# A change to a kernel

A Trainium2 kernel in raw Bass. Each change is traced through the code before it is run; then its result is given, and at the end why.

## The inputs

From the reference program:

~~~python
D_MODEL = 1024
BATCH = 1
SEQ = 512
DEPTH = 1
SSD_HEADDIM = 64
SSD_HEADS = 24
SSD_INNER = SSD_HEADS * SSD_HEADDIM
SSD_GROUPS = 4
SSD_STATE = 128
SSD_CONV = 5
SSD_CHUNK = 128
SSD_BC = 2 * SSD_GROUPS * SSD_STATE
XBC_DIM = SSD_INNER + SSD_BC
S5_GROUP = 16
S5_WIDTH = 768
S5_GROUPS = S5_WIDTH // S5_GROUP
S5_STATE = 64
N_BRANCHES = 2
IN_COLS = SSD_INNER + XBC_DIM + 2 * SSD_HEADS + S5_WIDTH + N_BRANCHES * D_MODEL
SPLITS = (SSD_INNER, SSD_INNER + XBC_DIM, SSD_INNER + XBC_DIM + 2 * SSD_HEADS,
          SSD_INNER + XBC_DIM + 2 * SSD_HEADS + S5_WIDTH)
N_EXPERTS = 16
EXPERT_FF = 2816
CAPACITY_FACTOR = 2
DEEPNORM_ALPHA = (2.0 * DEPTH) ** 0.25
DEEPNORM_BETA = (8.0 * DEPTH) ** -0.25
LN_EPS = 1e-5
RMS_EPS = 1e-5
F32 = jnp.float32
kernel_name = "hybrid_ssd_s5_ec_moe_deepnorm"
~~~

The reference program's inputs, by name, type and shape:

~~~text
x: float32 [1, 512, 1024]
w_in: float32 [1, 1024, 6960]
conv_w: float32 [1, 5, 2560]
conv_b: float32 [1, 2560]
ssd_a_log_f: float32 [1, 24]
ssd_a_log_b: float32 [1, 24]
ssd_dt_bias_f: float32 [1, 24]
ssd_dt_bias_b: float32 [1, 24]
ssd_d: float32 [1, 24]
ssd_norm_g: float32 [1, 1536]
w_out_ssd: float32 [1, 1536, 1024]
s5_a_re_f: float32 [1, 48, 64]
s5_a_im_f: float32 [1, 48, 64]
s5_log_step_f: float32 [1, 48]
s5_a_re_b: float32 [1, 48, 64]
s5_a_im_b: float32 [1, 48, 64]
s5_log_step_b: float32 [1, 48]
s5_b_re: float32 [1, 48, 64, 16]
s5_b_im: float32 [1, 48, 64, 16]
s5_c_re: float32 [1, 48, 16, 64]
s5_c_im: float32 [1, 48, 16, 64]
s5_d: float32 [1, 768]
w_glu_a: float32 [1, 768, 1024]
w_glu_b: float32 [1, 768, 1024]
w_o: float32 [1, 1024, 1024]
ln1_g: float32 [1, 1024]
ln1_b: float32 [1, 1024]
w_router: float32 [1, 1024, 16]
w_e1: float32 [1, 16, 1024, 2816]
w_e3: float32 [1, 16, 1024, 2816]
w_e2: float32 [1, 16, 2816, 1024]
ln2_g: float32 [1, 1024]
ln2_b: float32 [1, 1024]
~~~

## The kernel

This version passes the check below. Parts that the changes do not touch are left out, as marked.

~~~python
from contextlib import ExitStack
import numpy as np
import concourse.bass as bass
from concourse import mybir
F32 = mybir.dt.float32
ALU = mybir.AluOpType
ACT = mybir.ActivationFunctionType
AX = mybir.AxisListType
P = 128
D_MODEL, SEQ = 1024, 512
KT = D_MODEL // P
TT = SEQ // P
HEADS, HEADDIM, GROUPS = 24, 64, 4
HG = HEADS // GROUPS
GI = HG * HEADDIM
INNER = HEADS * HEADDIM
XBC = INNER + 2 * GROUPS * P
CONV = 5
S5_W, S5_K, S5_P = 768, 16, 64
S5_G = S5_W // S5_K
GP = S5_G // 2
T = 4
NC = SEQ // T
PARAMS = 24
QB = 4
NQ = GP // QB
# ... lines 27 to 35 left out
HALF_FF = FF // 2
BANKS = [(512 * i, min(512, HALF_FF - 512 * i)) for i in range(3)]
RUN = (4, 4, 11)
ROW_WORDS = (FF, FF, D_MODEL)
# ... lines 40 to 49 left out
class Space:
    def __init__(self, arena, at, end):
        self.arena, self.at, self.end = arena, at, end
    def take(self, *shape, parts=P):
        n = int(np.prod(shape))
        v = self.arena[0:parts, self.at:self.at + n]
        self.at += n
        assert self.at <= self.end, (self.at, self.end)
        if len(shape) > 1:
            names = "abcdef"[:len(shape)]
            v = v.rearrange(f"p ({' '.join(names)}) -> p {' '.join(names)}", **dict(zip(names, shape)))
        return v
# ... lines 62 to 99 left out
def ring_places(sizes, start, end, aside):
    at, places, behind = start, [], []
    for u, n in enumerate(sizes):
# ... lines 103 to 106 left out
        if at + n > end:
            at = start
# ... lines 109 to 112 left out
def encoder(nc, A, out):
    SL = weight_slices()
    PIECES = expert_pieces()
    piece_size = [(r1 - r0) * ROW_WORDS[w] for x, w, j, r0, r1 in PIECES]
    piece_of = {(x, w, j, r): i for i, (x, w, j, r0, r1) in enumerate(PIECES) for r in range(r0, r1)}
    FIRST_GATE = 4
    FIRST_XBC = FIRST_GATE + 4
    FIRST_Z = FIRST_XBC + XBC // 512
    GATES = 4 * TT
    EARLY = 2
    FILLS = GATES + 4
    fills_before = [EARLY + 3 * q for q in range(NQ)] + [FILLS]
    fill_bank = lambda t: (4, 7)[(t - EARLY) % 3 % 2]
    FIRST_MIX = FIRST_Z + GROUPS
    NW = 2
# ... lines 128 to 134 left out
    with ExitStack() as ctx:
        WORDS = 57040
        arena = ctx.enter_context(nc.sbuf_tensor("arena", [P, WORDS], F32))
        ps = ctx.enter_context(nc.psum_tensor("ps", [P, 8, 512], F32))
        def sem(name):
            return ctx.enter_context(nc.semaphore(name))
# ... lines 141 to 154 left out
        wring = Space(arena, W0, WORDS).take(NW, KT, 512)
        R = Space(arena, C0, W0)
        xT = R.take(KT, SEQ)
        router_words = 2 * KT * EXPERTS + 2 * EXPERTS
        top = W0 - router_words - S5_W // P * SEQ - INNER // P * SEQ
# ... lines 160 to 165 left out
        S = Space(arena, R.at, s5_end)
        x_nat = S.take(TT, D_MODEL)
        vbd = x_nat.rearrange("p a b -> p (a b)").rearrange("p (n g d r c) -> p n g d r c", n=2, g=QB, d=2, r=2)
        U = S.take(GP, NC)
        M = S.take(GP, P)
        vc = S.take(2, QB, 2, 2, (T + 1) * S5_K)
        wc = S.take(QB, 2, 2, T * S5_K)
        wbd = S.take(QB, 2, 2, P)
        wT = S.take(2, 4, P)
        bbar = S.take(2, 2, GP, S5_K)
        c_map = S.take(2, GP, S5_K)
        bpad = S.take(QB, 2, 2, 2 * S5_K)
        par = S.take(2, 3, GP)
        small = S.take(31, 2, GP)
        pt = S.take(2, 2, 2, GP, T + 1)
        toep = S.take(QB, 2 * T - 1, S5_K, parts=2 * S5_K)
        eye2, d_diag, d_col = S.take(S5_K, parts=32), S.take(GP, S5_K, parts=32), S.take(GP, parts=32)
        LEVELS = 7
        rot = S.take(2, LEVELS, 2, GP)
        pool_tmp = S.take(2, QB * NC)
        fine, coarse = S.take(2, 2 * GP, FINE), S.take(2, 2 * GP, NC // FINE)
        cos_t, sin_t = S.take(2, QB, NC), S.take(2, QB, NC)
        zr, zi, t1, t2 = (S.take(QB, NC) for _ in range(4))
        E = Space(arena, S.at, s5_end)
        b_raw, c_nat = E.take(2, GP, S5_K), E.take(GP // 8, 2, P)
        par_raw = E.take(6, P, parts=GP)
        ls_raw = E.take(2, 2, parts=GP)
        vec_a, vec_b, vec_d = E.take(P, parts=120), E.take(P, parts=INNER // P + 2 * KT), E.take(2 * S5_K, parts=GP)
# ... lines 194 to 197 left out
        xraw0 = S.take(4, SEQ + CONV - 1)
        toep_raw = S.take(512, parts=2 * S5_K)
        ang, ang_half = y5[:, 0:LEVELS * 2 * GP], gstage[:, 0:LEVELS * 2 * GP]
        Z_AHEAD = 2
        S = Space(arena, R.at, top)
# ... lines 203 to 208 stand in the diff
        st = S.take(2, 2, TT - 1, GI)
        xw = S.take(2, GI)
        ty = S.take(5, GI)
        rms = S.take(2, 4)
        S2 = Space(arena, S.at, top)
        xraw = S2.take(4, SEQ + CONV - 1)
        cacc = S2.take(4, SEQ)
        xc = S2.take(4, SEQ)
        S = Space(arena, S.at, top)
        dmat, emat, gmat = S.take(2, HG, P), S.take(HG, P), S.take(2, HG, P)
        S = Space(arena, S2.at - 4 * SEQ, top)
        diff_f, diff_b = S.take(HG, P), S.take(HG, P)
        bc_prod = S.take(SEQ)
        cum_rows = S.take(2, 2, HG, P)
        state_bank = (2, 3)
        S = Space(arena, late_at, top)
        small_at = S.at
        mix = S.take(TT, D_MODEL)
        mixT = S.take(2, KT, P)
        mix_end = S.at
        aside_at = S.at
# ... lines 230 to 234 left out
        ring_at = S.at
# ... lines 236 to 240 left out
        HALF, GK, OK = SEQ // 2, 3, 6
        S = Space(arena, ring_at + 11640, top)
# ... lines 243 to 246 left out
        with_sixth = S.take(2, HALF)
        with_fifth, one = flat_rest(mixT, "p a k t -> p (a k t)"), flat_rest(lnrow, "p a d -> p (a d)")
        rhs_out += [lnrow.rearrange("p a d -> p (a d)")[:, 0:OK * HALF].rearrange("p (k t) -> p k t", k=OK),
# ... lines 250 to 256 stand in the diff
        def factors(m):
            y, nk, w = (yT, OK, [wring[:, (mix_slice(m) + j) % NW, 0:OK] for j in range(2)]) if m % 3 == 2 else (
                ysT, GK, [wring[:, mix_slice(m) % NW, GK * j:GK * j + GK] for j in range(2)])
            a = [[y[:, nk * k:nk * k + nk, HALF * r:HALF * r + HALF] for k in range(2)] for r in range(2)]
            b = [[w[k][:, :, HALF * q:HALF * q + HALF] for q in range(2)] for k in range(2)]
            return a, b
        P1, P5, P6, P7, P2, P3, P4 = range(7)
        def product(m, x):
# ... lines 265 to 270 stand in the diff
            return 0 if c == TT - 1 and j else 1
        o_bank = ((3, 4), (6, 7))
        acc = x_res
        S = Space(arena, small_at, mix_end)
        slot_no = S.take(CAP)
        aff, slotv = S.take(TT, EXPERTS), S.take(TT, EXPERTS)
        S3 = Space(arena, S.at, small_at + D_MODEL)
        selgT = Space(arena, S.at, small_at + D_MODEL).take(TT, P)
# ... lines 279 to 285 left out
        S = Space(arena, S3.at, mix_end)
        over = S.take(TT, 2, EXPERTS)
        hid_at = S.at
# ... lines 289 to 299 left out
        v_ready w_ready rot_angle rot_sin rot_ready gate_ps gate_copied g_stored sg_loaded bd_ready in_ready
        toep_ps toep_copied toep_built toep_stored toep_loaded wT_ps wT_copied F_ps par_ready conv_tap sel_built
        tab_ready X_ready y5_ps y5_copied y5_stored yT5_loaded ysT_ready terms_ready quarter_sums one_copied dve_step act_step
        pool_step m_cleared maps_cleared xbc_ps xbc_raw conv_done silu_done nat_ps nat_copied z_ps z_silu
# ... lines 304 to 312 left out
        slice_loaded = [sem(f"slice_loaded_{i}") for i in range(NW)]
# ... lines 314 to 329 left out
        def _(sp):
            for c in range(TT):
                sp.dma_start(x_nat[:, c], A["x"][0][P * c:P * c + P]).then_inc(x_loaded[c], 16)
            def released(i):
                if i < FIRST_GATE:
                    return (s.u_ps, U_SLICES[i + 1]) if i < 3 else (s.dt_ps, 1)
# ... lines 336 to 342 stand in the diff
                    return s.mix_ps, TT
                half, j = divmod(i - FIRST_MIX, 4)
                m = 3 * half + min(j, 2)
                if j == 2:
                    return s.mix_ps, mix_at(m, 4)
                sp.wait_ge(s.terms_ready, terms_at(m, 4))
                return s.mix_ps, mix_at(m, 6)
            def slices(i0, i1):
                for i in range(i0, i1):
                    name, k0, nk, c0, w = SL[i]
                    if i >= NW:
                        sp.wait_ge(*released(i - NW))
                    src = w_rows[name].rearrange("(k p) n -> p k n", p=P)[:, k0:k0 + nk, c0:c0 + w]
                    sp.dma_start(wring[:, i % NW, 0:nk, 0:w], src).then_inc(slice_loaded[i % NW], 16)
            def toeplitz_blocks(q):
# ... lines 358 to 361 left out
                for b in range(2):
                    for t in range(T):
                        r0 = b * T * S5_K + t * S5_K
                        src = toep_dram.rearrange("(g b j) w -> b j g w", b=2, j=S5_K)[
                            b, :, QB * q:QB * q + QB, (T - 1 - t) * S5_K:(2 * T - 1 - t) * S5_K]
                        sp.dma_start(M[r0:r0 + S5_K, QB * q:QB * q + QB, b * T * S5_K:(b + 1) * T * S5_K], src).then_inc(s.toep_loaded, 16)
            def y_to_dram(q):
                sp.wait_ge(s.y5_copied, q + 1)
                for b in range(2):
                    for t in range(T):
                        r0 = b * T * S5_K + t * S5_K
# ... lines 373 to 393 left out
            sp.wait_ge(s.y5_stored, 16 * 2 * T * NQ)
# ... lines 395 to 411 left out
            for half in range(2):
                for j in range(2):
                    sp.dma_start(sg[:, half, j], g_dram[2 * half + j]).then_inc(s.sg_loaded, 16)
# ... lines 415 to 422 left out
            def load(i):
                x, w, j, r0, r1 = PIECES[i]
                n_ = RUN[w]
                src = w_e[w][x][P * n_ * j:P * n_ * (j + 1)].rearrange("(p k) d -> p k d", k=n_)[:, r0:r1].rearrange("p k d -> p (k d)")
                sp.dma_start(arena[:, piece_place[i]:piece_place[i] + piece_size[i]], src).then_inc(piece_loaded[i % LANDINGS], 16)
# ... lines 428 to 481 left out
        def _(pool):
# ... lines 483 to 523 left out
            def tables(q, d):
                gs = slice(GP * d + QB * q, GP * d + QB * q + QB)
                if q >= 1:
                    pool.wait_ge(s.X_ready, 2 * (q - 1) + d + 1)
# ... lines 528 to 538 left out
            for q in range(NQ):
                for d in range(2):
                    if d == 1 and q + 1 < NQ:
# ... lines 542 to 544 left out
                for q_ in ([1] if q == 0 else []) + ([q + 2] if q + 2 < NQ else []):
                    state_maps(pool, n, [maps_tmp[:, i, :] for i in range(4)], q_)
            def weighted_x(g, j):
                for d, c in ((0, j), (1, TT - 1 - j)):
# ... lines 549 to 552 left out
                    pool.tensor_tensor(xw[:, d].rearrange("p (h w) -> p h w", h=HG),
                                       xs[:, c, GI * g:GI * g + GI].rearrange("p (h w) -> p h w", h=HG),
                                       last(w_end[:, c, h0:h0 + HG], HEADDIM), ALU.mult).then_inc(s.xw_ready, 1)
            def differences(i):
# ... lines 557 to 561 left out
                pool.tensor_tensor(diff_f, cum_rows[:, i % 2, 0], last(cum[:, 0, c, h], P), ALU.subtract)
                pool.tensor_tensor(diff_b, cum_rows[:, i % 2, 1], last(cum[:, 1, c, h], P), ALU.subtract).then_inc(s.diff_ready, 1)
                if c == 0:
                    pool.wait_ge(s.silu_done, 17 + g)
# ... lines 566 to 571 stand in the diff
            weighted_x(0, 0)
            differences(1)
            weighted_x(0, 1)
# ... lines 575 to 586 left out
            for k in range(S5_W // P):
                pool.tensor_copy(ysT[:, k, :].rearrange("p (c s) -> p c s", s=T),
                                 ty5[:, k, :].rearrange("p (s c) -> p c s", s=T)).then_inc(s.ysT_ready, 1)
# ... lines 590 to 600 left out
        def _(act):
            n = Steps(act, s.act_step)
            def f(out, in_, func, **kw):
                return act.activation(out, in_, func, **kw)
            for d, side in enumerate("fb"):
# ... lines 606 to 634 left out
            for c in range(S5_W // P):
                act.wait_ge(s.u_ps, c + 1)
                f(uT[:, c, :].rearrange("p (s c) -> p c s", s=T), ps[:, c % 2, :].rearrange("p (c s) -> p c s", s=T),
                  ACT.Copy).then_inc(s.u_copied, 1)
                act.wait_ge(s.u_copied, c + 1)
                act.dma_start(u_dram[P * c:P * (c + 1)], uT[:, c, :].rearrange("p (s c) -> p s c", s=T)).then_inc(s.u_stored, 16)
# ... lines 641 to 650 left out
            def input_blocks(q):
                act.wait_ge(s.w_ready, q + 1)
                if q >= 1:
                    act.wait_ge(s.wT_ps, QB * q)
                    act.wait_ge(s.toep_ps, q)
# ... lines 656 to 662 left out
            def output_blocks(q):
# ... lines 664 to 671 left out
                r.then_inc(s.bd_ready, 1)
            def gate(t, bank):
                act.wait_ge(s.gate_ps, t + 1)
                if t >= 1:
                    act.wait_ge(s.g_stored, 16 * t)
                f(gstage, ps[:, bank, :], ACT.Sigmoid).then_inc(s.gate_copied, 1)
                act.wait_ge(s.gate_copied, t + 1)
                act.dma_start(g_dram[t // TT, :, t % TT, :], gstage).then_inc(s.g_stored, 16)
            def first_channels(t, bank):
                act.wait_ge(s.gate_ps, t + 1)
                f(xraw0[:, t - GATES, 2:2 + SEQ], ps[:, bank, :], ACT.Copy).then_inc(s.gate_copied, 1)
            def toeplitz_copied(q):
                act.wait_ge(s.toep_ps, q + 1)
                if q >= 1:
                    act.wait_ge(s.toep_built, q)
                f(toep_raw, ps[0:2 * S5_K, 4, :], ACT.Copy).then_inc(s.toep_copied, 1)
# ... lines 688 to 700 left out
            f(cum.rearrange("p d c h -> p (d c h)"), ps[:, 5, 0:8 * H], ACT.Copy)
# ... lines 702 to 704 left out
            f(y5[0:TT * H, 0:2 * P], ps[0:TT * H, 3, 0:2 * P], ACT.Copy).then_inc(s.seg_exp, 1)
            act.wait_ge(s.seg_exp, 2)
            act.dma_start(cum_dram.rearrange("d r q -> r d q"), y5[0:TT * H, 0:2 * P].rearrange("r (d q) -> r d q", d=2)).then_inc(s.cum_stored, 16)
            def gelu(q):
# ... lines 709 to 711 left out
                else:
                    act.wait_ge(s.y5_stored, 16 * 2 * T * q)
                f(y5, ps[:, 7, :], ACT.Gelu_apprx_tanh).then_inc(s.y5_copied, 1)
            for q in range(NQ):
                toeplitz_copied(q)
                for j in range(QB):
                    i = QB * q + j
                    act.wait_ge(s.wT_ps, i + 1)
                    if i >= 2:
                        act.wait_ge(s.F_ps, i - 1)
                    f(wT[:, i % 2].rearrange("p a b -> p (a b)"), ps[:, 5 + i % 2, :], ACT.Copy).then_inc(s.wT_copied, 1)
                if 1 <= q < NQ - 1:
# ... lines 724 to 726 left out
                for t in range(fills_before[q], fills_before[q + 1]):
                    (gate if t < GATES else first_channels)(t, fill_bank(t))
                    if q == 0 and t == fills_before[q] + 1:
                        input_blocks(1)
                        output_blocks(1)
                    elif 1 <= q < NQ - 1 and t == fills_before[q]:
                        output_blocks(q + 1)
            gelu(NQ - 1)
            def conv_gates(b):
                for j in range(4):
                    i = 4 * b + j
                    if i == 0:
                        act.wait_ge(s.y5_stored, 16 * 2 * T * NQ)
                        act.wait_ge(s.g_stored, 16 * GATES)
                    act.wait_ge(s.conv_done, i + 1)
                    if 4 <= i < 12:
                        act.wait_ge(s.nat_ps, i - 3)
                    dst = xc[:, j, :] if i < 12 else (bT[:, i - 12, :] if i < 16 else cT[:, i - 16, :])
                    f(dst, cacc[:, j, :], ACT.Silu).then_inc(s.silu_done, 1)
# ... lines 746 to 758 stand in the diff
                for j in range(4):
                    i = 4 * (b - 1) + j
                    if i < 16:
# ... lines 762 to 764 left out
                        f(dst, src, ACT.Copy).then_inc(s.nat_copied, 1)
                if b < XBC // 512:
                    conv_gates(b)
            def z_gate(g, c):
# ... lines 769 to 771 left out
                f(zg[g % 2][:, c, :], ps[:, int(g * TT + c == 1), 0:GI], ACT.Silu).then_inc(s.z_silu, 1)
# ... lines 773 to 783 left out
            def root(i):
                act.wait_ge(s.gate_ready, i + 1)
                n.link(f(ty[:, 1], ty[:, 3], ACT.Square, accum_out=rms[:, i % 2, 0:1]))
                f(rms[:, i % 2, 1:2], rms[:, i % 2, 0:1], ACT.Sqrt, scale=1.0 / GI, bias=eps_col).then_inc(s.rms_sqrt, 1)
            def y_copied(i):
                g, c = divmod(i, TT)
                act.wait_ge(s.yt_ps, i + 1)
                for j in range(3):
                    f(yT[:, 3 * g + j, P * c:P * c + P], ps[:, 1, P * j:P * (j + 1)], ACT.Copy,
                      scale=norm_g[:, 3 * g + j:3 * g + j + 1]).then_inc(s.yt_copied, 1)
            act.wait_ge(s.conv_done, 20)
# ... lines 795 to 817 left out
            def first_product_copied(m):
# ... lines 819 to 821 left out
                f(one, product(m, P1), ACT.Copy).then_inc(s.one_copied, 1)
# ... lines 823 to 831 left out
            def mix_transposed(c):
                for j in range(2):
# ... lines 834 to 836 left out
                    f(mixT[:, c % 2, 4 * j:4 * j + 4, :].rearrange("p a b -> p (a b)"), ps[:, 2 * j, :], ACT.Copy).then_inc(s.mixT_copied, 1)
# ... lines 838 to 840 left out
            def x_transposed(c):
                for j in range(2):
# ... lines 843 to 845 left out
                    f(hT[:, 4 * j:4 * j + 4, :].rearrange("p a b -> p (a b)"), ps[:, x_bank(c, j), :], ACT.Copy).then_inc(s.hT_copied, 1)
# ... lines 847 to 861 left out
            def token_rows(x):
                act.wait_ge(s.xin_ps, 2 * x + 1)
                f(tok_rows(x), ps[:, 7, :], ACT.Copy).then_inc(s.xin_copied, 1)
            def token_columns(x):
                act.wait_ge(s.xin_ps, 2 * x + 2)
                e = x % 2
                f(xin[:, :, 64 * e:64 * e + 64].rearrange("q (j t) a -> q t j a", j=2),
                  ps[:, 3, :].rearrange("q (t j a) -> q t j a", t=4, j=2), ACT.Copy).then_inc(s.xin_copied, 1)
# ... lines 870 to 873 left out
            def hidden_columns(x):
                for i, (c0, w) in enumerate(BANKS):
                    act.wait_ge(s.hidT_ps, 3 * x + i + 1)
                    f(hidT[:, 4 * i:4 * i + w // P, :].rearrange("p a b -> p (a b)"), ps[:, 3 + i, 0:w], ACT.Copy).then_inc(s.hidT_copied, 1)
            def expert_rows(x):
# ... lines 879 to 882 left out
                for n_ in range(2 if x + 1 < EXPERTS else 1):
                    f(ye[64 * e:64 * e + 64, 512 * n_:512 * n_ + 512], ps[64 * n_:64 * n_ + 64, 6, :], ACT.Copy).then_inc(s.ye_copied, 1)
            token_rows(0)
            token_columns(0)
            for x in range(EXPERTS):
# ... lines 888 to 893 left out
                if x % 2 == 0:
                    act.wait_ge(s.selT_ps, p + 1)
                    f(selgT.rearrange("p a b -> p (a b)"), ps[:, 2, :], ACT.Copy).then_inc(s.selT_copied, 1)
# ... lines 897 to 900 left out
            for c in range(TT):
                act.wait_ge(s.ln2_var, c + 1)
                f(mv[:, c, 2:3], mv[:, c, 1:2], ACT.Sqrt, bias=eps_col).then_inc(s.ln2_std, 1)
                if c < TT - 1:
                    act.wait_ge(s.ln2_rows, 2 * c + 2)
                    act.wait_ge(s.ln2_scale, c + 1)
                    f(acc[:, c, :], acc[:, c, :], ACT.Copy, scale=mv[:, c, 3:4]).then_inc(s.ln2_scaled, 1)
        @block.tensor
        def _(pe):
            def mm(out, lhsT, rhs, a, z):
                return pe.matmul(out, lhsT, rhs, start=a, stop=z)
            used = [0]
            def slice_wait():
                i = used[0]
                pe.wait_ge(slice_loaded[i % NW], 16 * (i // NW + 1))
# ... lines 916 to 926 left out
            def parameters_transposed():
# ... lines 928 to 936 left out
                pe.transpose(ps[0:2 * S5_K, 4, 292:316], vec_d, ident[0:GP, 0:GP]).then_inc(s.vec_ps, 1)
# ... lines 938 to 954 left out
            def gate(t, bank):
# ... lines 956 to 960 left out
                r.then_inc(s.gate_ps, 1)
            def first_channels(t, bank):
# ... lines 963 to 967 left out
                r.then_inc(s.gate_ps, 1)
# ... lines 969 to 979 left out
            mm(ps[:, 6, 0:8 * H].rearrange("p (c h) -> p c h", c=TT), ones, da, True, True).then_inc(s.seg_ps, 1)
            def toeplitz(q):
                pe.wait_ge(s.in_ready, q + 1)
                pe.wait_ge(s.v_ready, q + 1)
                if q >= 1:
                    pe.wait_ge(s.toep_copied, q)
                    pe.wait_ge(s.gate_copied, fills_before[q])
                for d in range(2):
                    i0 = 0 if d == 0 else S5_K
                    for g in range(QB):
                        at = (d * QB + g) * 64
                        for r in range(2):
                            ins = mm(ps[0:32, 4, at:at + 64], bpad[:, g, d, r, :], vc[:, q % 2, g, d, r, i0:i0 + 64], r == 0, r == 1)
                ins.then_inc(s.toep_ps, 1)
            def states(q):
                pe.wait_ge(s.in_ready, q + 1)
                pe.wait_ge(s.u_loaded, 16 * 2 * T)
                if q == 0:
                    pe.wait_ge(s.seg_exp, 2)
                    pe.wait_ge(s.gate_copied, EARLY)
                if q >= 1:
                    pe.wait_ge(s.X_ready, 2 * q)
                for g in range(QB + 1):
# ... lines 1003 to 1009 left out
                    if g >= 1:
                        i = QB * q + g - 1
                        pe.wait_ge(s.wT_copied, i + 1)
                        for k in range(4):
                            r = mm(ps[:, k, P * (g - 1):P * g], wT[:, i % 2, k, :], U[:, i, :], True, True)
                        r.then_inc(s.F_ps, 1)
            def outputs(q):
                pe.wait_ge(s.X_ready, 2 * (q + 1))
                pe.wait_ge(s.bd_ready, q + 1)
                pe.wait_ge(s.toep_loaded, 16 * 2 * T * (q + 1))
                pe.wait_ge(s.gate_copied, fills_before[q] + 2 if q + 1 < NQ else FILLS - 1)
                if q >= 1:
                    pe.wait_ge(s.y5_copied, q)
                for g in range(QB):
                    o = ps[:, 7, P * g:P * g + P]
                    mm(o, M[:, QB * q + g, :], U[:, QB * q + g, :], True, False)
                    for k in range(4):
                        r = mm(o, vbd[:, q % 2, g, k // 2, k % 2, :], X[:, q % 2, k // 2, k % 2, g, :], False, k == 3)
                r.then_inc(s.y5_ps, 1)
            for q in range(NQ):
# ... lines 1030 to 1038 left out
                for t in range(fills_before[q], fills_before[q + 1]):
                    if t >= fills_before[q] + 2:
                        pe.wait_ge(s.gate_copied, t - 1)
                    elif t == fills_before[q]:
                        pe.wait_ge(s.toep_copied, q + 1)
# ... lines 1044 to 1059 stand in the diff
                for j in range(4):
                    i = 4 * (b - 1) + j
                    if i < 16:
# ... lines 1063 to 1069 left out
            def z_tile(g, c, w):
# ... lines 1071 to 1073 left out
                for k in range(KT):
                    r = mm(ps[:, int(t == 1), 0:GI], xT[:, k, P * c:P * c + P], w[:, k, 0:GI], k == 0, k == KT - 1)
                r.then_inc(s.z_ps, 1)
            def added_states(g, j):
                for d, c in ((0, j), (1, TT - 1 - j)):
# ... lines 1079 to 1082 left out
                    mm(ps[:, state_bank[d], 0:GI], bn[:, c, P * g:P * g + P], xw[:, d, :], True, True).then_inc(s.st_ps, 1)
            def scores(i):
# ... lines 1085 to 1087 left out
                if c == 0:
                    pe.wait_ge(s.bc_ready, g + 1)
                    for k in range(TT):
                        mm(ps[:, 4, P + k:P + k + 1], bc_prod[:, P * k:P * k + P], ones[:, 0:1], True, True)
                q = slice(P * c, P * c + P)
                mm(ps[:, 4, 0:P], bT[:, g, q], cT[:, g, q], True, True).then_inc(s.cb_ps, 1)
            def y_products(i):
# ... lines 1095 to 1101 left out
                if c < TT - 1:
                    mm(ps[:, 7, 0:GI], cT[:, g, q], st[:, g % 2, 1, c, :], True, True)
                pe.wait_ge(s.g_ready, i + 1)
                for j in range(HG):
                    h0 = GI * g + HEADDIM * j
                    r = mm(ps[:, 5, HEADDIM * j:HEADDIM * j + HEADDIM], gmat[:, i % 2, j, :], xs[:, c, h0:h0 + HEADDIM], True, True)
# ... lines 1108 to 1116 left out
            def mix_tile(c, w):
                for kk in range(2 * GK):
                    r = mm(ps[:, m_bank[c], :], ysT[:, kk, P * c:P * c + P], w[:, kk, :], kk == 0, kk == 2 * GK - 1)
# ... lines 1120 to 1124 left out
            def mix_product(m, x, lhs, rhs):
                n = lhs.shape[1]
                for t in range(2):
                    for k in range(n):
                        r = mm(product(m, x)[:, t, :], lhs[:, k, P * t:P * t + P], rhs[:, k, :], k == 0, k == n - 1)
                r.then_inc(s.mix_ps, 1)
            def mix_products(m):
                a, b = factors(m)
                sa, tb = (lhs_out, rhs_out) if m % 3 == 2 else ([lhs_glu[:, j] for j in range(4)], [rhs_glu[:, j] for j in range(4)])
                slice_wait()
                if m >= 2:
                    pe.wait_ge(*taken(max(m - 2, 0), 3))
                mix_product(m, P1, a[0][0], b[0][0])
                pe.wait_ge(s.terms_ready, terms_at(m, 1))
                if m >= 2:
                    pe.wait_ge(s.one_copied, m - 1)
                mix_product(m, P5, sa[0], tb[0])
                pe.wait_ge(s.terms_ready, terms_at(m, 2))
                if m >= 2:
                    pe.wait_ge(s.quarter_sums, sums_at(m - 1, 2))
                mix_product(m, P6, sa[1], tb[1])
                pe.wait_ge(s.terms_ready, terms_at(m, 3))
                mix_product(m, P7, sa[2], tb[2])
                if m % 3 == 2:
                    slice_wait()
                pe.wait_ge(*taken(m - 1, 0))
# ... lines 1151 to 1164 stand in the diff
            pe.wait_ge(s.silu_done, 20)
            for j in range(TT - 1):
                added_states(0, j)
# ... lines 1168 to 1196 left out
            for m in range(1, 6):
                mix_products(m)
            w_o = []
            def mix_transposed(c):
                pe.wait_ge(s.mix_ready, TT + (3 if c < 2 else 4))
                if c == 0:
                    pe.wait_ge(s.one_copied, 5)
                else:
                    pe.wait_ge(s.mixT_copied, 2 * c)
                for j in range(2):
                    for k in range(4):
                        kk = 4 * j + k
                        r = pe.transpose(ps[:, 2 * j, P * k:P * k + P], mix[:, c, P * kk:P * kk + P], ident)
                    r.then_inc(s.mixT_ps, 1)
            def out_product(c, between, late):
# ... lines 1212 to 1216 left out
                for j in range(2):
                    if c == 0:
                        w_o.append(slice_wait())
                    for k in range(KT):
                        r = mm(ps[:, o_bank[c % 2][j], :], mixT[:, c % 2, k, :], w_o[j][:, k, :], k == 0, k == KT - 1)
# ... lines 1222 to 1236 left out
            def router(c):
                for k in range(KT):
                    if k % 4 == 0:
                        pe.wait_ge(s.hT_copied, 2 * c + k // 4 + 1)
                    r = mm(ps[:, 5, EXPERTS * c:EXPERTS * c + EXPERTS], hT[:, k, :], w_r[:, 0, k, :], k == 0, k == KT - 1)
# ... lines 1242 to 1274 left out
            mm(counts[:, :, 1, :], ones_l, first(above, TT), False, True).then_inc(s.slot_ps, 1)
            def weight_row(x, w, j, r):
# ... lines 1277 to 1279 left out
                at = piece_place[i] + (r - PIECES[i][3]) * ROW_WORDS[w]
# ... lines 1281 to 1299 left out
            def up(x, which):
                e = x % 2
                for k in range(KT):
                    w = weight_row(x, which, k // 4, k % 4)
                    for i, (c0, n_) in enumerate(BANKS):
                        for hf in range(2):
                            at = HALF_FF * hf + c0
# ... lines 1307 to 1339 left out
            def scatter(p):
                for k in range(2 * TT):
# ... lines 1342 to 1346 left out
                    mm(ps[:, 6 + k % 2, :], selgT[:, c, :], ye[:, 512 * j:512 * j + 512], True, True).then_inc(s.sc_ps, 1)
# ... lines 1348 to 1384 left out
            for c in range(TT):
                if c == TT - 1:
                    sum_so_far(c, 1)
                for j in range(2):
                    mm(ps[:, final_bank[c][j], :], selgT[:, c, :], ye[:, 512 * j:512 * j + 512], False, True).then_inc(s.sc_ps, 1)
        @block.vector
        def _(dve):
# ... lines 1392 to 1412 left out
            def maps(q):
# ... lines 1414 to 1416 left out
                if q >= 2:
                    dve.wait_ge(s.toep_ps, q - 1)
                    dve.wait_ge(s.bd_ready, q - 1)
# ... lines 1420 to 1455 left out
            dve.tensor_copy(par.rearrange("p a b c -> p (a b c)"), ps[:, 4, 0:6 * GP]).then_inc(s.par_ready, 1)
# ... lines 1457 to 1535 left out
            def toeplitz_rows(q):
# ... lines 1537 to 1544 left out
                tt(o[:, :, T - 1, :], o[:, :, T - 1, :], k[:, 0, :, 0, :], ALU.add).then_inc(s.toep_built, 1)
            def recur(q, d):
                dve.wait_ge(s.F_ps, QB * (q + 1))
# ... lines 1548 to 1558 left out
                n.link(tt(f_im, f_im, t2, ALU.subtract))
# ... lines 1560 to 1572 left out
                n.done(tt(o[0], o[0], e(f_re), ALU.subtract))
                tt(o[1], o[1], e(f_im), ALU.add).then_inc(s.X_ready, 1)
                n.wait()
                dve.wait_ge(s.X_ready, 2 * q + d + 1)
            for q in range(NQ):
                if q + 1 < NQ:
                    maps(q + 1)
                if q == 0:
                    dve.wait_ge(s.seg_exp, 1)
                    n.done(tt(w_end, w_end, dtime, ALU.mult))
                    n.done(tt(dt_step, dtime[:, :, HEADS:], dtime[:, :, 0:HEADS], ALU.subtract))
                toeplitz_rows(q)
                for d in range(2):
                    recur(q, d)
            dve.wait_ge(s.y5_ps, NQ)
# ... lines 1588 to 1604 stand in the diff
                            dve.wait_ge(s.conv_tap, (CONV - 1) * i + k)
                            r = stt(cacc[:, j], raw[:, j, k:k + SEQ], conv_w[:, i, k:k + 1], cacc[:, j], ALU.mult, ALU.add)
                        r.then_inc(s.conv_tap if k < CONV - 1 else s.conv_done, 1)
# ... lines 1608 to 1612 left out
            def carry(g, j):
                for d, c in ((0, j), (1, TT - 1 - j)):
# ... lines 1615 to 1617 left out
                    if j:
# ... lines 1619 to 1622 left out
                        tt(to, to, ps[:, state_bank[d], 0:GI], ALU.add).then_inc(s.carried, 1)
                    else:
                        dve.wait_ge(s.st_ps, i + 1)
                        dve.tensor_copy(to, ps[:, state_bank[d], 0:GI]).then_inc(s.carried, 1)
# ... lines 1627 to 1658 left out
            for i in range(GROUPS * TT):
                g, c = divmod(i, TT)
                f, b = slice(HG * g, HG * g + HG), slice(HEADS + HG * g, HEADS + HG * g + HG)
                gi = slice(GI * g, GI * g + GI)
# ... lines 1663 to 1668 left out
                if c >= 1:
                    terms.append(ps[:, 6, 0:GI])
                    n.done(tt(h3(terms[-1]), h3(terms[-1]), bc(e_cs[:, c, f]), ALU.mult))
                if c < TT - 1:
                    terms.append(ps[:, 7, 0:GI])
# ... lines 1674 to 1677 left out
                y = ps[:, 5, 0:GI]
# ... lines 1679 to 1687 left out
            normalized(GROUPS * TT - 1)
            def lhs_term(m, k):
                (a11, a12), (a21, a22) = factors(m)[0]
# ... lines 1691 to 1697 stand in the diff
                t = rhs_out if m % 3 == 2 else [rhs_glu[:, j] for j in range(4)]
                x, y = ((b12, b11), (b22, t[0]), (b22, b12), (b21, t[1]))[k]
                i = mix_slice(m) + (1 if m % 3 == 2 and k else 0)
                dve.wait_ge(slice_loaded[i % NW], 16 * (i // NW + 1))
                if k:
                    dve.wait_ge(s.terms_ready, terms_at(m, k))
                tt(t[k], x, y, ALU.subtract).then_inc(s.terms_ready, 1)
            def first_sums(m):
                dve.wait_ge(s.one_copied, m)
                dve.wait_ge(s.mix_ps, mix_at(m, 1 + P6))
                tt(with_sixth, one, product(m, P6), ALU.add).then_inc(s.quarter_sums, 1)
                dve.wait_ge(s.quarter_sums, sums_at(m, 1))
                tt(with_fifth, with_sixth, product(m, P5), ALU.add).then_inc(s.quarter_sums, 1)
                dve.wait_ge(s.mix_ps, mix_at(m, 1 + P7))
                dve.wait_ge(s.quarter_sums, sums_at(m, 2))
# ... lines 1713 to 1882 left out
            for c in range(TT):
# ... lines 1884 to 1889 left out
                for j in range(2):
                    o = slice(512 * j, 512 * j + 512)
                    stt(acc[:, c, o], ps[:, final_bank[c][j], :], mv[:, c, 0:1], lnrow[:, 0, o], ALU.subtract, ALU.mult).then_inc(s.ln2_rows, 1)
# ... lines 1893 to 1910 left out
~~~

## The check

Each version is built for the chip and then run in the instruction-level simulator with its race detector on. The run must end, and the outputs must be finite and agree with the reference within bounds. A version can fail by a data race, a semaphore race, a deadlock, NaN or inf, wrong values, a read of memory that it has not written, or a refusal by the build. The simulator fills memory that was never written with NaN and refuses most reads of bytes that still belong to an earlier tile. The race detector takes semaphore waits and drains, with what follows from them, as order. Queue order serves between TensorE's matmuls and transposes, except in the row-tile case below; on another engine it does not order a compute instruction's write after an earlier compute instruction's read, whatever the distance. It also counts as data races, when nothing orders them, two engines on one PSUM bank and 32-partition quadrant, reads included; two matmuls from different row tiles of one tiling mode into one bank and quadrant; and two Pool instructions in which different Q7 cores both read or both write the same 16 partitions, the cores being counted from each operand's start partition. A wait on an engine's compute instruction covers its earlier compute instructions. Most reads of SBUF or PSUM bytes last written under another tensor's name are refused, padding included.

## Change 1, to the kernel above

~~~diff
--- before.py
+++ after.py
@@ -203,6 +203,9 @@
         xs = S.take(TT, INNER)
         bn = S.take(TT, GROUPS * P)
         bT, cT = S.take(GROUPS, SEQ), S.take(GROUPS, SEQ)
+        S2 = Space(arena, S.at, top)
+        x_sums, w_sums = S2.take(4, KT // 2, SEQ // 2), S2.take(4, KT // 2, SEQ // 2)
+        upper = S2.take(2, SEQ // 2)
         zg_odd, zg_even = S.take(TT, GI), S.take(TT, GI)
         zg = (zg_even, zg_odd)
         ty5 = Space(arena, S.at - TT * GI, top).take(S5_W // P, SEQ)
@@ -250,7 +253,8 @@
                     mixT.rearrange("p a k t -> p (a k t)")[:, 0:OK * HALF].rearrange("p (k t) -> p k t", k=OK)]
         S = Space(arena, ring_at - TT * D_MODEL - 2 * 6 - TT * 4 - KT * P, ring_at)
         lhs_out = [S.take(OK, HALF) for _ in range(2)] + [yT[:, 0:OK, HALF:SEQ], S.take(OK, HALF)]
-        terms_at = lambda m, k: 2 * k if m == 1 else 8 + 4 * (m - 1) + k
+        TERMS = 4 * (XBC // 512 - 1)
+        terms_at = lambda m, k: TERMS + (2 * k if m == 1 else 8 + 4 * (m - 1) + k)
         mix_at = lambda m, n: n if m == 0 else TT + 7 * (m - 1) + n
         sums_at = lambda m, n: 7 * (m - 1) + n
         mix_slice = lambda m: FIRST_MIX + m + (m > 2)
@@ -265,6 +269,17 @@
             return ps[:, product_banks[(7 * (m - 1) + x) % 8], :].rearrange("p (t w) -> p t w", t=2)
         def quarter(buf, r, q):
             return buf[:, 2 * r:2 * r + 2, HALF * q:HALF * q + HALF]
+        channel_bank = (5, 6, 7, 0, 1, 4)
+        channels_done = lambda b, n=6: 4 + 7 * (b - 2) + n + 1 if b >= 2 else 4 * b
+        sums_done = lambda b, n=6: 4 + 7 * (b - 2) + n + 1
+        freed_by = (3, 0, 5, 2, 3, 4, 6)
+        def channel_product(b, n):
+            return ps[:, channel_bank[(7 * (b - 2) + n) % 6], :].rearrange("p (t w) -> p t w", t=2)
+        def channel_blocks(b):
+            half = KT // 2
+            w = wring[:, (FIRST_XBC + b) % NW]
+            return ([[w[:, half * k:half * k + half, 256 * r:256 * r + 256] for k in range(2)] for r in range(2)],
+                    [[xT[:, half * k:half * k + half, 256 * q:256 * q + 256] for q in range(2)] for k in range(2)])
         quarters = ((1, 1), (0, 0), (0, 1), (1, 0))
         quarter_product = (P7, P2, P3, P4)
         def x_bank(c, j):
@@ -336,7 +351,7 @@
                 if i < FIRST_XBC:
                     return s.gate_ps, TT * (i - FIRST_GATE + 1)
                 if i < FIRST_Z:
-                    return (s.xbc_ps, 4 * (i - FIRST_XBC)) if i > FIRST_XBC else (s.gate_ps, FILLS)
+                    return (s.xbc_ps, channels_done(i - FIRST_XBC)) if i > FIRST_XBC else (s.gate_ps, FILLS)
                 if i < FIRST_MIX:
                     return s.z_ps, TT * (i - FIRST_Z + 1)
                 if i == FIRST_MIX:
@@ -566,6 +581,32 @@
                     if g >= 1:
                         pool.wait_ge(s.cb_ps, i - TT + 1)
                     pool.tensor_tensor(bc_prod, bT[:, g, :], cT[:, g, :], ALU.mult).then_inc(s.bc_ready, 1)
+            pool.wait_ge(s.F_ps, GP)
+            pool.wait_ge(s.toep_ps, NQ)
+            pool.wait_ge(s.bd_ready, NQ)
+            t_, (b00, b01), (b10, b11) = [x_sums[:, k] for k in range(4)], *channel_blocks(2)[1]
+            sub, n_terms = ALU.subtract, 0
+            for k, (x, y) in enumerate(((b01, b00), (b11, t_[0]), (b11, b01), (t_[1], b10))):
+                if k in (1, 3):
+                    pool.wait_ge(s.terms_ready, k)
+                pool.tensor_tensor(t_[k], x, y, sub).then_inc(s.terms_ready, 1)
+            for b in range(2, XBC // 512):
+                i = FIRST_XBC + b
+                pool.wait_ge(slice_loaded[i % NW], 16 * (i // NW + 1))
+                s_, ((a00, a01), (a10, a11)) = [w_sums[:, k] for k in range(4)], channel_blocks(b)[0]
+                n0 = 4 * (b - 1)
+                if b > 2:
+                    pool.wait_ge(s.xbc_ps, channels_done(b - 1, 2))
+                pool.tensor_tensor(s_[0], a10, a11, ALU.add).then_inc(s.terms_ready, 1)
+                pool.wait_ge(s.terms_ready, n0 + 1)
+                pool.tensor_tensor(s_[1], s_[0], a00, sub).then_inc(s.terms_ready, 1)
+                pool.wait_ge(s.terms_ready, n0 + 2)
+                if b > 2:
+                    pool.wait_ge(s.xbc_ps, channels_done(b - 1, 3))
+                pool.tensor_tensor(s_[3], a01, s_[1], sub).then_inc(s.terms_ready, 1)
+                if b > 2:
+                    pool.wait_ge(s.xbc_ps, channels_done(b - 1, 5))
+                pool.tensor_tensor(s_[2], a00, a10, sub).then_inc(s.terms_ready, 1)
             pool.wait_ge(s.nat_ps, 12)
             differences(0)
             pool.wait_ge(s.nat_copied, 16)
@@ -746,13 +787,10 @@
             for b in range(1, XBC // 512 + 1):
                 for j in range(4):
                     i = 4 * b + j
-                    if i < 20:
+                    if b == 1:
                         act.wait_ge(s.xbc_ps, i - 3)
-                        if b == 1:
-                            act.wait_ge(s.toep_loaded, 16 * 2 * T * NQ)
-                            act.wait_ge(s.X_ready, 2 * NQ)
-                        else:
-                            act.wait_ge(s.conv_done, 4 * b)
+                        act.wait_ge(s.toep_loaded, 16 * 2 * T * NQ)
+                        act.wait_ge(s.X_ready, 2 * NQ)
                         f(xraw[:, j, 2:2 + SEQ], ps[:, 5 + j if i < 6 else i % 2, :], ACT.Copy).then_inc(s.xbc_raw, 1)
                 if b == 1:
                     conv_gates(0)
@@ -1044,16 +1082,38 @@
                     elif q >= 1:
                         pe.wait_ge(s.y5_copied, q)
                     (gate if t < GATES else first_channels)(t, fill_bank(t))
+            def channel_products(b):
+                (a00, a01), (a10, a11) = channel_blocks(b)[0]
+                (b00, b01), (b10, b11) = channel_blocks(b)[1]
+                s_, t_ = [w_sums[:, k] for k in range(4)], [x_sums[:, k] for k in range(4)]
+                n0 = 4 * (b - 1)
+                for n_, (x, y, term) in enumerate(((a00, b00, 0), (s_[1], t_[1], n0 + 2), (s_[0], t_[0], 0), (s_[3], b11, n0 + 3),
+                                                   (a01, b10, 0), (s_[2], t_[2], n0 + 4), (a11, t_[3], 0))):
+                    t = 7 * (b - 2) + n_
+                    if t >= 6:
+                        pe.wait_ge(s.xbc_raw, sums_done(2 + (t - 6) // 7, freed_by[(t - 6) % 7]))
+                    elif t == 2:
+                        pe.wait_ge(s.y5_copied, NQ)
+                    elif t == 5:
+                        pe.wait_ge(s.gate_copied, FILLS)
+                    else:
+                        pe.wait_ge(s.xbc_raw, (1, 2, 0, 3, 4)[t])
+                    if term:
+                        pe.wait_ge(s.terms_ready, term)
+                    for h_ in range(2):
+                        for k in range(KT // 2):
+                            r = mm(channel_product(b, n_)[:, h_, :], x[:, k, P * h_:P * h_ + P], y[:, k, :], k == 0, k == KT // 2 - 1)
+                    r.then_inc(s.xbc_ps, 1)
             for b in range(1, XBC // 512 + 1):
                 if b < XBC // 512:
                     w = slice_wait()
-                    for j in range(4):
+                    if b >= 2:
+                        channel_products(b)
+                    for j in range(4 if b == 1 else 0):
                         i = 4 * b + j
                         if i == 6:
                             pe.wait_ge(s.X_ready, 2 * NQ)
                             outputs(NQ - 1)
-                        if i >= 8:
-                            pe.wait_ge(s.xbc_raw, i - 5)
                         for k in range(KT):
                             r = mm(ps[:, 5 + j if i < 6 else i % 2, :], w[:, k, P * j:P * j + P], xT[:, k, :], k == 0, k == KT - 1)
                         r.then_inc(s.xbc_ps, 1)
@@ -1151,14 +1211,15 @@
                 mix_product(m, P2, a[0][1], b[1][0])
                 pe.wait_ge(*taken(m - 1, 1))
                 if m == 1:
-                    pe.wait_ge(s.terms_ready, 7)
+                    pe.wait_ge(s.terms_ready, TERMS + 7)
                 mix_product(m, P3, sa[3], b[1][1])
                 pe.wait_ge(s.terms_ready, terms_at(m, 4))
                 pe.wait_ge(*taken(m - 1, 2))
                 mix_product(m, P4, a[1][1], tb[3])
             w = slice_wait()
-            pe.wait_ge(s.xbc_raw, 16)
+            pe.wait_ge(s.xbc_raw, sums_done(XBC // 512 - 1, freed_by[1]))
             z_tile(0, 0, w)
+            pe.wait_ge(s.xbc_raw, sums_done(XBC // 512 - 1))
             pe.wait_ge(s.silu_done, 17)
             pe.wait_ge(s.nat_copied, 16)
             scores(0)
@@ -1588,17 +1649,45 @@
             half = CONV // 2
             n.done(dve.memset(xraw[:, :, 0:half], 0.0))
             n.done(dve.memset(xraw[:, :, half + SEQ:], 0.0))
+            def upper_channels(b):
+                p1, p6, p5, p3, p2 = (channel_product(b, i) for i in range(5))
+                left, right = (xraw[:, 0:2, 2 + 256 * q:258 + 256 * q] for q in range(2))
+                if b == 2:
+                    dve.wait_ge(s.xbc_raw, 4)
+                dve.wait_ge(s.xbc_ps, channels_done(b, 1))
+                tt(upper, p1, p6, ALU.add).then_inc(s.xbc_raw, 1)
+                dve.wait_ge(s.xbc_raw, sums_done(b, 0))
+                dve.wait_ge(s.xbc_ps, channels_done(b, 2))
+                tt(right, upper, p5, ALU.add).then_inc(s.xbc_raw, 1)
+                dve.wait_ge(s.xbc_raw, sums_done(b, 1))
+                dve.wait_ge(s.xbc_ps, channels_done(b, 3))
+                tt(right, right, p3, ALU.add).then_inc(s.xbc_raw, 1)
+                dve.wait_ge(s.xbc_ps, channels_done(b, 4))
+                tt(left, p1, p2, ALU.add).then_inc(s.xbc_raw, 1)
+            def lower_channels(b):
+                p5, p7, p4 = (channel_product(b, i) for i in (2, 5, 6))
+                left, right = (xraw[:, 2:4, 2 + 256 * q:258 + 256 * q] for q in range(2))
+                dve.wait_ge(s.xbc_ps, channels_done(b, 5))
+                tt(upper, upper, p7, ALU.add).then_inc(s.xbc_raw, 1)
+                dve.wait_ge(s.xbc_raw, sums_done(b, 4))
+                tt(right, upper, p5, ALU.add).then_inc(s.xbc_raw, 1)
+                dve.wait_ge(s.xbc_ps, channels_done(b, 6))
+                tt(left, upper, p4, ALU.subtract).then_inc(s.xbc_raw, 1)
             for b in range(XBC // 512):
                 raw = xraw if b else xraw0
                 n.wait()
                 for j in range(4):
                     i = 4 * b + j
+                    if b >= 2 and j == 0:
+                        upper_channels(b)
+                    if b >= 2 and j == 2:
+                        lower_channels(b)
                     for k in range(CONV):
                         if k == 0:
                             if b == 0:
                                 dve.wait_ge(s.gate_copied, GATES + i + 1)
                             else:
-                                dve.wait_ge(s.xbc_raw, i - 3)
+                                dve.wait_ge(s.xbc_raw, i - 3 if b == 1 else sums_done(b, 3 if j < 2 else 6))
                                 dve.wait_ge(s.silu_done, i - 3)
                             r = ts(cacc[:, j], raw[:, j, 0:SEQ], conv_w[:, i, 0:1], conv_b[:, i:i + 1], ALU.mult, ALU.add)
                         else:
@@ -1691,7 +1780,7 @@
                 t = lhs_out if m % 3 == 2 else [lhs_glu[:, j] for j in range(4)]
                 x, y, op = ((a21, a22, ALU.add), (t[0], a11, ALU.subtract), (a11, a21, ALU.subtract), (a12, t[1], ALU.subtract))[k]
                 if k:
-                    dve.wait_ge(s.terms_ready, 2 * k if m == 1 else 8 + k)
+                    dve.wait_ge(s.terms_ready, TERMS + (2 * k if m == 1 else 8 + k))
                 tt(t[k], x, y, op).then_inc(s.terms_ready, 1)
             def rhs_term(m, k):
                 (b11, b12), (b21, b22) = factors(m)[1]
~~~

### Trace

1. The hunks in order.
 - Layout: `x_sums`, `w_sums` (4×4×256 words each) and `upper` (512) on S2 at S.at, over `zg_odd`, `zg_even` and beyond.
 - `TERMS = 4 * (XBC // 512 - 1)` shifts `terms_at`.
 - Helpers: `channel_bank`, `channels_done`, `sums_done`, `freed_by`, `channel_product`, `channel_blocks`.
 - SP: `released` for xbc slices uses `channels_done`.
 - Pool: term building on `terms_ready`.
 - ACT: copies to `xraw` only for b == 1.
 - PE: `channel_products(b)` for b = 2..4; later `xbc_raw` waits changed.
 - DVE: `upper_channels`, `lower_channels`, conv waits, `TERMS` in `lhs_term`.

2. Constants. INNER = 1536, XBC = 2560, XBC//512 = 5, so b = 0..4. TERMS = 16. Pool increments: 4 for the x terms, then 4 for each of b = 2, 3, 4, total 16. This matches. `n0 = 4*(b-1)` gives 4, 8, 12, which matches the count before each b.

3. Algebra. With A as w^T quarters and B as x quarters: s0 = a10+a11, s1 = s0-a00, s2 = a00-a10, s3 = a01-s1. t0 = b01-b00, t1 = b11-t0, t2 = b11-b01, t3 = t1-b10. Winograd: P1 = a00b00, P2 = a01b10, P3 = s3·b11, P4 = a11·t3, P5 = s0·t0, P6 = s1·t1, P7 = s2·t2. C00 = P1+P2, C01 = P1+P6+P5+P3, C10 = P1+P6+P7-P4, C11 = P1+P6+P7+P5. Product order is P1, P6, P5, P3, P2, P7, P4. `upper` = P1+P6, right = +P5+P3, left = P1+P2; the lower half adds P7, right +P5, left -P4. All agree.

4. Block indices: `a[r][k]` takes columns 256r of w (channels) and k-half; `b[k][q]` takes tokens 256q. a01 is r=0, k=1, correct. Product shape [P,2,256] is one bank, 512 words; each h_ is an M = 128 channel tile. Channel 256r+128h maps to xraw row 2r+h: `xraw[:, 0:2]` and `2:4`. Right.

5. `xbc_ps`: b=1 gives 4, then 7 each. `channels_done(b,n)` = 4+7(b-2)+n+1: b=2,n=0 is 5; total 25. `channels_done(1)` = 4. SP: `released(i)` for i−FIRST_XBC = 1..4, and `released(i-NW)` gates the load of slice i. Is `i - FIRST_XBC` the slice index or one more? Old text: `4 * (i - FIRST_XBC)` for i > FIRST_XBC; slice FIRST_XBC+1 (b=1) gives 4, consistent.
 The reload of a slot also needs Pool's reads of w to be done. PE's P4 is last, with P7 waiting on terms n0+4, so channels_done(b,6) follows all Pool reads of w: s_[2] is the last Pool instruction, increment n0+4, and P7 waits for it. Closed.

6. `xbc_raw`: b=1 ACT gives 4, then DVE gives upper 4 and lower 3, i.e. 7 per b. `sums_done(2,0)` = 5. The order is upper 0, right 1, right 2, left 3, upper+P7 4, right 5, left 6. The mixed-engine increments here need ordering, as PE and DVE wait for partial counts: DVE b=2 waits `xbc_raw` 4 first. Good. PE waits on 1..4 hold before DVE can add, since DVE waits 4.

7. PE bank reuse. t = 7(b-2)+n, bank t%6. t≥6 needs the readers of product t-6. `freed_by` by n: P1 (n=0) is read by increments 0 and 3, so 3. P6 by 0. P5 by 1 and 5, so 5. P3 by 2. P2 by 3. P7 by 4. P4 by 6. All right.
 t=6: bank 5, waits sums_done(2,3) = 8. That needs P1..P2 and no P7. No cycle. t=8 (b=3,n=1) waits on product 2, sums_done(2,5), after P7 only. t=12 (b=3,n=5) waits product 6, sums_done(2,6), fine. t=13 (b=3,n=6) waits product 7 (P1 of b=3), sums_done(3,3) = 15, needing b=3 P2 (t=11): fine. t=15 (b=4,n=1) waits on product 9 (b=3, n=2), sums_done(3,5): needs P7, issued. t=14 waits product 8 (n=1), sums 0 of b=3. Fine.

8. First six products. Banks 5,6,7,0,1,4. Old b=1 used banks: i=4: 5, i=5: 6, i=6: 0, i=7: 1. t=0 bank 5 waits xbc_raw 1; t=1 bank 6 waits 2; t=2 bank 7 waits y5_copied NQ (outputs(NQ-1) in bank 7, then gelu); t=3 bank 0 waits 3; t=4 bank 1 waits 4; both correct by `(1, 2, 0, 3, 4)[t]`. t=5 bank 4 waits gate_copied FILLS = 20: bank 4 last holds a fill or toeplitz(3); the fill follows toep_copied, and `toep_copied` is ordered on ACT before later gates. Fills 16..19 end at t=19; fill_bank(19): 17%3=2, %2=0 → 4. Good.

9. nat transposes. Between products, PE for b runs transposes of block b-1 into unprinted banks (lines 1063 to 1069 left out). If they use banks 2 and 3 they avoid the channel banks (0,1,4,5,6,7), which is why the set of six leaves 2 and 3. ACT copies follow in nat. The lines are left out.

10. Deadlock across b. ACT: b=1 copies, conv_gates(0), nat copies of b-1, conv_gates(1), b=2 nat copies, conv_gates(2). DVE b=2 waits silu_done i-3 for `cacc`. For i=8 it waits silu 5, from conv_gates(1). `xraw` WAR: lower/upper at b writes `xraw` rows read by conv at b-1.

11. Is that WAR ordered on DVE? upper_channels(b) writes `xraw[:,0:2]` right, read earlier by the last stt of b-1 with k=4, and by ts. Queue order does not order it. For b=2, readers are i=4,5 of b=1. Before upper's `right`, waits: `n.wait()` (Steps, possibly void), xbc_raw, xbc_ps. Old ACT waited `conv_done 4*b`. Does `xbc_ps` imply it? Product chains reach PE, whose only conv-related waits before the first six products of b=2 are through the nat transposes: PE transposes of block b-1 wait silu_done (unprinted), which depends on conv_done. At b=2, channel_products(2) runs before transposes of block 1; PE has then passed only the transposes of block 0. So the `xbc_ps` counts that upper_channels(2) waits for say nothing about conv_done 8.

12. Does DVE itself wait late in b=1? Each k≥1 waits `conv_tap (CONV-1)*i + k`, which covers earlier instructions of the engine. For i=7, k=4 waits conv_tap 32, the k=3 stt of i=7. A wait on an engine's compute instruction covers its earlier compute instructions, so everything through i=7,k=3 is complete, the i=4,5,6 reads included. Only the i=7,k=4 read of xraw row 3 stays open. upper writes rows 0:2 only. Closed for upper.

13. lower_channels(b) writes rows 2:4, row 3 read by i=7,k=4. Before it, at j=0,1 of b=2 conv_tap waits for i=8,9 cover that instruction. Closed. Within b: lower comes before j=2 and i=9,k=4 reads row 1, not 2:4. `upper` buffer: at b=3 upper overwrites `upper`, last read by lower(2), covered by conv_tap waits. In lower(2), `tt(upper, upper, p7)` follows the read of `upper` by increment 1, waited at sums_done(b,1) before increment 2. Closed; left does not touch it.

14. In lower: waits sums_done(b,4) before reading upper in both. In upper: `right` right+p3 waits increment 1. Conv j=0 waits sums_done(b,3); j=2 sums_done(b,6). Good. ts(cacc[j]) WAR against silu by silu_done i-3: i=8 is 5, good. ACT/DVE banks: DVE reads channel banks while PE writes others; ACT nat banks are separate.

15. `xraw` against ACT b=1 writes: DVE waited 4. The conv b=1 waits i-3 stay. PE `z_tile(0,0)` bank 0 (t==1 false): products in bank 0: t%6==3 → t=3,9,15. t=15 is b=4,n=1, freed by sums_done(4,0); present. But does z bank 0 clash with anything later? t=16 bank 1, released by sums_done(4). Scores use bank 4 after sums_done(4): good.

16. Pool reads of buffers: does x_sums overlay live data? The region at S.at (after cT) lies over the S5 scratch. Pool waits F_ps GP, toep_ps NQ, bd_ready NQ. Words 4096×2+512 = 8704 past S.at. S.at = R.at + xs 6144 + bn 2048 + bT,cT 4096 = 12288 (and any hidden lines 200 to 202 none). So the range is R.at+12288..20992.

17. S5 layout from R.at: x_nat 4096; U 24·128 = 3072 → 7168; M 3072 → 10240; vc 2·4·2·2·80 = 2560 → 12800; wc 4·4·64 = 1024 → 13824; wbd 2048 → 15872; wT 1024 → 16896; bbar 2·2·24·16 = 1536 → 18432; c_map 768 → 19200; bpad 512 → 19712; par 144 → 19856; small 31·48 = 1488 → 21344. The new buffers cover vc's tail, wc, wbd, wT, bbar, c_map, bpad, par and part of small. x_sums is 12288..16384, w_sums ..20480, upper ..20992.
 wc, wbd and wT: reads end by F_ps GP. vc is read by PE toeplitz (toep_ps), ACT output_blocks (bd_ready). bbar and c_map are read by maps on DVE and Pool before bd. bpad is read by toeplitz. The part of `small` under w_sums holds map values used before then. toep lies above 21344.
 M (7168..10240) is untouched. `upper` over small words: rot and tables read other tensors, and `recur`'s scans, which read `modulus` = v(20) there, are VectorE's own and waited for by `n.wait()` before `upper_channels(2)`. DVE `maps` reads precede v_ready, and bd_ready follows it.

18. Do the conv buffers overlap? xraw is taken from S2 at S.at after zg, ty5, `st`, `xw`, `ty`, `rms`. zg: 2·1536 = 3072 → 15360; st 2·2·3·384 = 4608 → 19968; xw 768 → 20736; ty 1920 → 22656; rms 8 → 22664. xraw begins at 22664, above 20992. dmat starts there too. So the overlap is with zg, ty5, st, xw, ty. ty5 sits at S.at - 1536, i.e. 13824..16896, over x_sums and w_sums.

19. Who writes these after? z_silu into zg[0] = `zg_even` 13824..15360: x_sums rows 1536..3072 in. PE z_tile comes after all channel products, so ACT z_silu follows z_ps. Closed. `weighted_x(0,0)` writes xw at 19968..20736: w_sums (16384..20480) and upper (20480..20992). Pool waits nat_ps 12 and nat_copied 16 first. nat_copied 16 requires transposes of block 3, issued at PE's b=4 iteration after channel_products(4). That covers PE reads of w_sums. For `upper`: DVE's lower_channels(4) reads at increments 4 to 6.

20. Is xw[1]'s write of 20352..20736 ordered after lower_channels(4)? weighted_x's printed waits are partly left out. nat_copied 16 needs block 3's silu 16 and channel_products(4) issued, which waits t=20 on product 14 (b=4,n=0), sums_done(4,3). It does not need increments 4..6 of b=4. Does anything in Pool's path wait silu 17 or conv 20? differences(0) has `if c == 0: pool.wait_ge(s.silu_done, 17 + g)` → silu_done 17. silu 17 is conv i=16, j=0 of b=4, which precedes lower_channels(4). So silu_done 17 does not cover increments 4..6. bc_prod needs that.

21. Between lies `weighted_x(0,0)`, then `differences(1)`, `weighted_x(0,1)`. The first writes xw[:,0] at 19968..20352 and xw[:,1] at 20352..20736, overlapping `upper` 20480..20992 by 256 words. bn for added_states comes from nat; PE waits silu 20 for it, but Pool writes before. Lines 549 to 552 hold Pool's waits: likely on st_ps for reuse and perhaps w_end. In the first trip no st_ps exists.

22. Check `S.at` for errors: `zg_odd, zg_even = S.take(TT, GI), S.take(TT, GI)` with TT·GI = 1536, the sum as in step 18. The hit stands: `upper` row words 0..255 sit under xw[1]. Pool's bc_prod also: S2.at - 4·SEQ is over xc, elsewhere. DVE after silu 17 still has i=17's taps, then lower(4). Pool needs nat_copied 16 and, through differences(0), silu_done 17; P7 is done early, but DVE conv of i=16 and 17 (ten ops of 512) runs between. Pool, with differences(0) done after silu 17, reaches weighted_x about when DVE is in i=17, so Pool writes xw[1] before DVE reads `upper`.

23. Outcome: with no printed wait on xbc_raw or conv_done 19 or later in Pool, the write to xw[1] and DVE's read and write of `upper` are unordered. The first consequence would be a reported data race, with corruption behind it. The uncertainty is lines 549 to 552 and the lines round `pool.wait_ge(s.nat_copied, 16)`; the wait there was enough for the old layout, whose only neighbour was S5 scratch. Everything else closes: counts, algebra, bank reuse and slice release. The forecast is a data race on `upper` against `xw`, held moderately because of the left-out waits.

Verdict before the run: it fails with a data race (chance of passing: 42 in 100).

### Result

The version was refused by the build.

~~~text
AssertionError: tensor_tensor: in0 and in1 cannot both be in PSUM; an instruction reads at most one non-scalar input from PSUM (copy one to SBUF first)
  line 1998, in kernel: encoder(nc, aps, out)
  line 1451, in encoder: @block.vector
  line 1682, in _: upper_channels(b)
  line 1658, in upper_channels: tt(upper, p1, p6, ALU.add).then_inc(s.xbc_raw, 1)
~~~

## Trying a fix

The build names `tensor_tensor` and refuses `in0` and `in1` both in PSUM, at `tt(upper, p1, p6, ALU.add)` in `upper_channels`. Both operands come from `channel_product`, a slice of `ps`; `tt(left, p1, p2, ALU.add)` in the same function has the same slip, while the other five sums take one product each. The Trainium skill's PSUM page allows a VectorE instruction one tensor input from PSUM. P1 therefore has to reach SBUF first. Copying it into `left` serves both sums without new space, since `left` is to hold P1 + P2 anyway. The copy needs its own completion count, so each block adds eight to `xbc_raw`, and `sums_done` must follow. Step 20 also holds: no printed Pool wait keeps `xw` off `upper` until `lower_channels(4)` is done, so that wait is added.

~~~diff
--- before.py
+++ after.py
@@ -272,5 +272,5 @@
         channel_bank = (5, 6, 7, 0, 1, 4)
         channels_done = lambda b, n=6: 4 + 7 * (b - 2) + n + 1 if b >= 2 else 4 * b
-        sums_done = lambda b, n=6: 4 + 7 * (b - 2) + n + 1
+        sums_done = lambda b, n=6: 4 + 8 * (b - 2) + n + 2
         freed_by = (3, 0, 5, 2, 3, 4, 6)
         def channel_product(b, n):
@@ -611,4 +611,5 @@
             differences(0)
             pool.wait_ge(s.nat_copied, 16)
+            pool.wait_ge(s.xbc_raw, sums_done(XBC // 512 - 1))
             weighted_x(0, 0)
             differences(1)
@@ -1656,5 +1657,7 @@
                     dve.wait_ge(s.xbc_raw, 4)
                 dve.wait_ge(s.xbc_ps, channels_done(b, 1))
-                tt(upper, p1, p6, ALU.add).then_inc(s.xbc_raw, 1)
+                dve.tensor_copy(left, p1).then_inc(s.xbc_raw, 1)
+                dve.wait_ge(s.xbc_raw, sums_done(b, -1))
+                tt(upper, left, p6, ALU.add).then_inc(s.xbc_raw, 1)
                 dve.wait_ge(s.xbc_raw, sums_done(b, 0))
                 dve.wait_ge(s.xbc_ps, channels_done(b, 2))
@@ -1664,5 +1667,5 @@
                 tt(right, right, p3, ALU.add).then_inc(s.xbc_raw, 1)
                 dve.wait_ge(s.xbc_ps, channels_done(b, 4))
-                tt(left, p1, p2, ALU.add).then_inc(s.xbc_raw, 1)
+                tt(left, left, p2, ALU.add).then_inc(s.xbc_raw, 1)
             def lower_channels(b):
                 p5, p7, p4 = (channel_product(b, i) for i in (2, 5, 6))
~~~

Every sum now reads one product from PSUM. Index -1 names the copy, indices 0 to 6 keep their meaning, and block 2 counts 5 to 12. The earlier taps' reads of `left` are covered by later `conv_tap` waits, and its update follows the wait on index 0. Pool's new wait depends on nothing that Pool issues later. Remaining risks are left-out waits on `xbc_raw` or `terms_ready`, and a hidden overlay of S5 scratch under the new buffers. Passing is somewhat more likely than not. Chance of passing: 69 in 100.

The patched version passed the check.

The run confirms that all seven sums now pass the build and that the new count of eight per block holds in the simulator; the patched version was not run on a chip. The patch cures the refusal. `freed_by[0]` still names index 3, although the copy now ends the reads of P1's bank, so index -1 would do. Pool's added wait holds `weighted_x(0, 0)` until the last sum is done; whether left-out waits already gave that order was not tested alone.

## Why change 1 failed

The deciding rule counts tensor inputs of one VectorE instruction: at most one may lie in PSUM, as the message says and the Trainium skill's PSUM page states. That the two products sit in different banks makes no difference. Before the change these rows of `xraw` were filled by ScalarE copies with one PSUM input each, and VectorE's taps read only SBUF tensors.

On a chip. The build refuses this version, so no program exists and nothing reaches a chip.

The trace in hindsight. Step 14 says nothing false but leaves the gap. It walked `upper_channels` for its waits only and never set down the memory of each operand. Step 3 had already written "`upper` = P1+P6", and step 4 had placed each product in one bank; joined, these show an instruction with two PSUM inputs. The printed `channel_product`, which returns a slice of `ps`, showed it before the run. Step 8 has a slip that changes nothing: with NQ = GP // QB = 6, the last toeplitz in bank 4 is toeplitz(5), not toeplitz(3).

The false step is step 23: it forecast a data race as the outcome and closed "everything else", although the build could not accept `tt(upper, p1, p6, ALU.add)`. The overlap is arithmetically sound: `upper` at 20480..20992 meets xw[1] at 20352..20736 in 256 words. Whether it races without an added wait was not run. The patched version keeps the overlap and orders it, with Pool waiting for the last sum before `weighted_x(0, 0)`.

To carry over. When a change makes VectorE read PSUM, write each operand's memory beside every new instruction with two tensor inputs, and look for two PSUM tensor inputs before tracing waits.
